# A change to a kernel

A Trainium2 kernel in Tile. Each change is traced through the code before it is run; then its result is given, and at the end why.

## The inputs

From the reference program:

~~~python
D_MODEL = 2048
BATCH = 1
SEQ = 256
DEPTH = 1
HG_HEADS = 8
HG_KDIM = 128
HG_VDIM = 128
HG_QF = HG_HEADS * HG_KDIM
HG_WIDTH = HG_HEADS * HG_VDIM
HG_CHUNK = 64
AT_HEADS = 16
AT_KV_HEADS = 2
AT_HEAD_DIM = 64
AT_GROUP = AT_HEADS // AT_KV_HEADS
AT_WIDTH = AT_HEADS * AT_HEAD_DIM
AT_KV_WIDTH = AT_KV_HEADS * AT_HEAD_DIM
WINDOW = 128
BLOCK = 128
D_FF = 4 * D_MODEL
EPS = 1e-6
SPLIT_SIZES = (HG_QF, HG_QF, HG_WIDTH, HG_WIDTH, AT_WIDTH, AT_KV_WIDTH, AT_KV_WIDTH, D_MODEL, D_MODEL)
D_IN = sum(SPLIT_SIZES)
kernel_name = "hybrid_hgrn2_swa_sink_gated"
_drawn_inputs = setup_inputs
def setup_inputs(seed: int = 0) -> dict:
    key = jax.random.key(seed)
    ks = jax.random.split(key, 14)
    f32 = jnp.float32
    L = DEPTH
    return {
        "x": jax.random.normal(ks[0], (BATCH, SEQ, D_MODEL), f32),
        "norm_mix": 1.0 + 0.1 * jax.random.normal(ks[1], (L, D_MODEL), f32),
        "w_in": jax.random.normal(ks[2], (L, D_MODEL, D_IN), f32) * D_MODEL ** -0.5,
        "lb_logits": 0.5 * jax.random.normal(ks[3], (L, HG_QF), f32),
        "hg_norm": 1.0 + 0.1 * jax.random.normal(ks[4], (L, HG_VDIM), f32),
        "q_norm": 1.0 + 0.1 * jax.random.normal(ks[5], (L, AT_HEAD_DIM), f32),
        "k_norm": 1.0 + 0.1 * jax.random.normal(ks[6], (L, AT_HEAD_DIM), f32),
        "sinks": 0.5 * jax.random.normal(ks[7], (L, AT_HEADS), f32),
        "w_hg_out": jax.random.normal(ks[8], (L, HG_WIDTH, D_MODEL), f32) * HG_WIDTH ** -0.5,
        "w_at_out": jax.random.normal(ks[9], (L, AT_WIDTH, D_MODEL), f32) * AT_WIDTH ** -0.5,
        "w_out": jax.random.normal(ks[10], (L, D_MODEL, D_MODEL), f32) * D_MODEL ** -0.5,
        "norm_ffn": 1.0 + 0.1 * jax.random.normal(ks[11], (L, D_MODEL), f32),
        "w_up": jax.random.normal(ks[12], (L, D_MODEL, D_FF), f32) * D_MODEL ** -0.5,
        "w_down": jax.random.normal(ks[13], (L, D_FF, D_MODEL), f32) * (0.5 * D_FF ** -0.5),
    }
def setup_inputs(seed=0):
    import zlib
    import numpy as np
    out = dict(_drawn_inputs(seed))
    spreads = {}
    factors = {'q_norm': 3.847, 'k_norm': 3.766, 'sinks': 36.931}
    for name, (base, spread) in spreads.items():
        noise = np.random.default_rng([zlib.crc32(name.encode()), seed]).standard_normal(out[name].shape)
        drawn = base * np.exp(spread * noise) if base else spread * noise
        out[name] = __import__('jax').numpy.asarray(drawn.astype(out[name].dtype))
    for name, factor in factors.items():
        out[name] = (out[name] * factor).astype(out[name].dtype)
    return out
~~~

## The kernel

This version passes the check below.

~~~python
import math
from contextlib import ExitStack
import numpy as np
import concourse.bass as bass
import concourse.tile as tile
from concourse import mybir
from concourse._compat import with_exitstack
F32 = mybir.dt.float32
F32R = mybir.dt.float32r
I32 = mybir.dt.int32
AF = mybir.ActivationFunctionType
ALU = mybir.AluOpType
AX = mybir.AxisListType
PSUM = bass.MemoryType.PSUM
P = 128
T = 256
D = 2048
KT = D // P
EPS = 1e-6
HG_HEADS = 8
AT_HEADS = 16
CHUNK = 64
D_FF = 8192
LN2 = math.log(2.0)
N_IN = 74
N_UP = D_FF // P
N_DOWN = 2 * KT * 2
C_ID, C_DIST, C_MASK = 0, 128, 512
R_ONES, R_BLK = 0, 128
C_W = 640
R_W = 256
P_NM, P_NF, P_LB, P_HGN, P_QN, P_KN, P_SINK = 0, 16, 32, 40, 41, 42, 43
P_W = 59
@with_exitstack
def trunk_kernel(
    ctx: ExitStack,
    tc: tile.TileContext,
    x: bass.AP,
    par: bass.AP,
    cst: bass.AP,
    csr: bass.AP,
    w_in: bass.AP,
    w_mix: bass.AP,
    w_out: bass.AP,
    w_up: bass.AP,
    w_down: bass.AP,
    out: bass.AP,
):
    nc = tc.nc
    ctx.enter_context(tc.manual_schedule())
    base = ctx.enter_context(tc.tile_pool(name="base", bufs=1))
    raws = ctx.enter_context(tc.tile_pool(name="raws", bufs=4))
    split = ctx.enter_context(tc.tile_pool(name="split", bufs=3))
    ev = ctx.enter_context(tc.tile_pool(name="ev", bufs=2))
    psm = ctx.enter_context(tc.tile_pool(name="psm", bufs=4, space=PSUM))
    pss = ctx.enter_context(tc.tile_pool(name="pss", bufs=4, space=PSUM))
    chunks = (
        [w_in[i] for i in range(N_IN)]
        + [w_mix[i] for i in range(KT)]
        + [w_out[i] for i in range(KT)]
        + [w_up[i] for i in range(N_UP // 2)]
        + [w_down[i] for i in range(N_DOWN // 2)]
        + [w_up[i] for i in range(N_UP // 2, N_UP)]
        + [w_down[i] for i in range(N_DOWN // 2, N_DOWN)]
    )
    S_MIX = N_IN
    S_OUT = S_MIX + KT
    S_FF = S_OUT + KT
    S_END = len(chunks)
    AHEAD = 3
    N_START = 4
    T_START = 10
    START_LEAD = 4
    params = base.tile([P, P_W], F32, name="params")
    consts = base.tile([P, C_W], F32, name="consts")
    cr = base.tile([P, R_W], F32R, name="cr")
    rstd = base.tile([P, T], F32, name="rstd")
    lb = base.tile([P, HG_HEADS], F32, name="lb")
    omlb = base.tile([P, HG_HEADS], F32, name="omlb")
    kn8 = base.tile([P, 1], F32, name="kn8")
    ident = consts[:, C_ID : C_ID + P]
    ones = cr[:, R_ONES : R_ONES + P]
    blk64 = cr[:, R_BLK : R_BLK + P]
    dist = consts[:, C_DIST : C_DIST + 384]
    mask = consts[:, C_MASK : C_MASK + P].bitcast(I32)
    hgn = params[:, P_HGN : P_HGN + 1]
    qng = params[:, P_QN : P_QN + 1]
    kng = params[:, P_KN : P_KN + 1]
    raw_of, hi_of, lo_of = {}, {}, {}
    def load(i):
        if i < S_END:
            raw_of[i] = raws.tile([P, KT, P], F32, tag="raw", name=f"raw{i}")
            nc.sync.dma_start(raw_of[i], chunks[i])
    def split_hi(h):
        i, q = divmod(h, 2)
        if N_START <= i < S_END:
            hi = hi_of[h] = split.tile([P, 8, P], F32R, tag="hi", bufs=4, name=f"hi{h}")
            nc.scalar.copy(hi, raw_of[i][:, 8 * q : 8 * q + 8, :])
    def split_lo(h):
        i, q = divmod(h, 2)
        if N_START <= i < S_END:
            lo = lo_of[h] = split.tile([P, 8, P], F32R, tag="lo", bufs=3, name=f"lo{h}")
            nc.vector.tensor_sub(lo, raw_of[i][:, 8 * q : 8 * q + 8, :], hi_of[h].bitcast(F32))
    def split_act(dst, src, copy=nc.scalar.copy):
        copy(dst[..., 0, :], src)
        nc.vector.tensor_sub(dst[..., 1, :], src, dst[..., 0, :].bitcast(F32))
    def mm_part(ps, act, k0, hi, lo, first, last):
        n = hi.shape[1]
        for k in range(n):
            nc.tensor.matmul(
                ps,
                lhsT=hi[:, k, :],
                rhs=act[:, k0 + k, :, :].rearrange("p a t -> p (a t)"),
                start=(first and k == 0),
                stop=False,
            )
            nc.tensor.matmul(
                ps[:, T : 2 * T],
                lhsT=lo[:, k, :],
                rhs=act[:, k0 + k, 0, :],
                start=False,
                stop=(last and k == n - 1),
            )
    def psum_main(i):
        return psm.tile([P, 2 * T], F32, tag="mm", name=f"mm{i}")
    def psum_side(n):
        return pss.tile([P, 512], F32, tag="sd", name=n)
    def total(ps, n):
        t = ev.tile([P, T], F32, tag="t", name=f"t{n}")
        s = ev.tile([P, T], F32, tag="s", bufs=3, name=f"s{n}")
        nc.scalar.copy(t, ps[:, T : 2 * T])
        nc.vector.tensor_add(s, ps[:, 0:T], t)
        return s
    def mean_eps(ps, n, v):
        nc.vector.tensor_scalar(v, ps, 1.0 / n, EPS, ALU.mult, ALU.add)
        return v
    def rsqrt_start(v, new, name):
        r, t = new(f"r_{name}"), new(f"t_{name}")
        nc.scalar.activation(r, v, AF.Ln)
        nc.scalar.activation(r, r, AF.Exp, scale=-0.5)
        nc.scalar.activation(t, r, AF.Square)
        return v, r, t
    def rsqrt_finish(v, r, t):
        nc.vector.scalar_tensor_tensor(t, t, -0.5, v, ALU.mult, ALU.mult)
        nc.vector.scalar_tensor_tensor(r, t, 1.5, r, ALU.add, ALU.mult)
        return r
    pools = {}
    def open_pool(name, bufs):
        st = ExitStack()
        pools[name] = (st, st.enter_context(tc.tile_pool(name=name, bufs=bufs)))
        return pools[name][1]
    def close_pool(name):
        pools.pop(name)[0].close()
    pe_side, post = {}, {}
    def at_pe(s, f):
        pe_side.setdefault(s, []).append(f)
    def at_post(s, f):
        post.setdefault(s, []).append(f)
    acts = {}
    def new_act(key, tag):
        acts[key] = base.tile([P, KT, 2, T], F32R, tag=tag, name=key)
        return acts[key]
    hT = new_act("hT", "A")
    xs = base.tile([P, KT, 2, T], F32, tag="C", name="xs")
    xv = xs[:, :, 0, :]
    sqv = xs[:, :, 1, :]
    nc.scalar.preload_act_table(AF.Exp)
    nc.scalar.dma_start(params, par)
    ap_pool = open_pool("aq", 1)
    aqz = ap_pool.tile([P, 8, T], F32, name="aqz")
    akz = ap_pool.tile([P, T], F32, name="akz")
    avz = ap_pool.tile([P, T], F32, name="avz")
    avt = ap_pool.tile([P, 2, P], F32, name="avt")
    start = open_pool("start", 6)
    cr0 = aqz[:, 0, :]
    raw0 = [start.tile([P, KT, P], F32, bufs=1, name=f"raw{i}") for i in range(N_START)]
    def load_x(lo, hi):
        nc.sync.dma_start(xv[:, lo:hi, :], x[:, lo:hi, :])
    def load_w(i, q):
        nc.sync.dma_start(raw0[i][:, 4 * q : 4 * q + 4, :], chunks[i][:, 4 * q : 4 * q + 4, :])
    load_x(0, 1)
    load_w(0, 0)
    load_x(1, 4)
    for i in range(1, N_START):
        load_w(i, 0)
    for q in range(1, 4):
        load_x(4 * q, 4 * q + 4)
        for i in range(N_START):
            load_w(i, q)
    load(N_START)
    load(N_START + 1)
    nc.sync.dma_start(cr0, csr)
    nc.sync.dma_start(consts, cst)
    load(N_START + 2)
    def x_part(lo, hi):
        for k in range(lo, hi):
            g = params[:, P_NM + k : P_NM + k + 1]
            nc.scalar.activation(hT[:, k, 0, :], xv[:, k, :], AF.Copy, scale=g)
            nc.vector.scalar_tensor_tensor(
                hT[:, k, 1, :], xv[:, k, :], g, hT[:, k, 0, :].bitcast(F32), ALU.mult, ALU.subtract
            )
        nc.gpsimd.tensor_mul(sqv[:, lo:hi, :], xv[:, lo:hi, :], xv[:, lo:hi, :])
    units = [(i, q) for q in range(4) for i in range(N_START)]
    start_w = {}
    def start_split(n):
        if n >= len(units):
            return
        i, q = units[n]
        if i == 0 and q > 0:
            x_part(4 * q, 4 * q + 4)
            nc.gpsimd.tensor_add(sqv[:, 0:4, :], sqv[:, 0:4, :], sqv[:, 4 * q : 4 * q + 4, :])
        src = raw0[i][:, 4 * q : 4 * q + 4, :]
        hi = start.tile([P, 4, P], F32R, tag="shi", name=f"shi{n}")
        lo = start.tile([P, 4, P], F32R, tag="slo", name=f"slo{n}")
        nc.scalar.copy(hi, src)
        nc.vector.tensor_sub(lo, src, hi.bitcast(F32))
        start_w[n] = hi, lo
    x_part(0, 1)
    start_split(0)
    x_part(1, 4)
    for n in range(1, START_LEAD):
        start_split(n)
    def fold_squares():
        for n in (2, 1):
            nc.gpsimd.tensor_add(sqv[:, 0:n, :], sqv[:, 0:n, :], sqv[:, n : 2 * n, :])
    def constants():
        nc.vector.tensor_copy(cr, cr0)
        nc.vector.tensor_scalar(kn8, kng, 0.125, None, ALU.mult)
    def lower_bounds():
        logit = params[:, P_LB : P_LB + HG_HEADS]
        nc.vector.tensor_sub(lb, logit, logit)
        nc.scalar.activation(lb, lb, AF.Exp)
        nc.scalar.preload_act_table(AF.Sqrt)
        nc.vector.reciprocal(omlb, lb)
        nc.vector.tensor_mul(lb, lb, omlb)
        nc.vector.tensor_sub(lb, lb, lb)
        nc.vector.tensor_scalar(omlb, lb, -1.0, 1.0, ALU.mult, ALU.add)
    def sums(ps, lhsT, hi, lo):
        nc.tensor.matmul(ps, lhsT=lhsT, rhs=hi, start=True, stop=False)
        nc.tensor.matmul(ps, lhsT=lhsT, rhs=lo, start=False, stop=True)
    def rstd_tile(src, name):
        box = {}
        def parts():
            box["p"] = ev.tile([P, 2, T], F32R, tag="q", bufs=1, name=f"q_{name}")
            split_act(box["p"], src())
        def pe():
            box["ps"] = psum_side(f"ms_{name}")
            sums(box["ps"][:, 0:T], ones, box["p"][:, 0, :], box["p"][:, 1, :])
        def fin():
            v = ev.tile([P, T], F32, tag="t", name=f"v_{name}")
            r = ev.tile([P, T], F32, tag="s", bufs=3, name=f"r_{name}")
            nc.vector.tensor_scalar(v, box["ps"][:, 0:T], 1.0 / D, EPS, ALU.mult, ALU.add)
            nc.scalar.activation(r, v, AF.Sqrt)
            nc.vector.reciprocal(rstd, r)
            nc.vector.tensor_mul(r, rstd, rstd)
            nc.vector.tensor_mul(r, r, v)
            nc.vector.tensor_scalar(r, r, -0.5, 1.5, ALU.mult, ALU.add)
            nc.vector.tensor_mul(rstd, rstd, r)
        return parts, pe, fin
    parts, pe, fin = rstd_tile(lambda: sqv[:, 0, :], "1")
    at_post(2, lower_bounds)
    at_post(8, constants)
    at_post(6, fold_squares)
    at_post(8, parts)
    at_pe(8, pe)
    at_post(9, fin)
    evac = {}
    def evac_z(ps, n, dst):
        s = total(ps, n)
        nc.gpsimd.tensor_mul(dst, s, rstd)
    hg = {}
    def to_hgrn():
        close_pool("start")
        hg["pool"] = hp = open_pool("hg", 1)
        hg["aT"] = [hp.tile([P, 4, P], F32, name=f"aT{i}") for i in range(2)]
        for t in hg["aT"]:
            nc.gpsimd.memset(t, 0.0)
    def group(g):
        b = 8 * g
        H = (2 * g, 2 * g + 1)
        st = {}
        def g2(n):
            return hg["pool"].tile([P, 2, T], F32, tag="g2", bufs=9, name=f"{n}_{g}")
        def g2r(n):
            return hg["pool"].tile([P, 4, P], F32R, tag="g2", bufs=9, name=f"{n}_{g}")
        def zt():
            if "z" not in st:
                st["z"] = hg["pool"].tile([P, 6, T], F32, tag="z", bufs=2, name=f"z_{g}")
            return st["z"]
        def vt():
            if "vT" not in st:
                st["vT"] = hg["pool"].tile([P, 2, T], F32, tag="vT", name=f"vT_{g}")
            return st["vT"]
        for j in range(6):
            evac[b + j] = [(1, 0, lambda ps, n, j=j: evac_z(ps, n, zt()[:, j, :]))]
        for j in range(2):
            evac[b + 6 + j] = [(1, 0, lambda ps, n, j=j: evac_z(ps, n, vt()[:, j, :]))]
        def post_sig():
            z = zt()
            sg = st["sg"] = hg["pool"].tile([P, 4, T], F32, tag="sg", name=f"sg_{g}")
            nc.scalar.activation(z[:, 0:2, :], z[:, 0:2, :], AF.Sigmoid)
            nc.scalar.activation(sg, z[:, 2:6, :], AF.Sigmoid)
        def post_fg():
            z = zt()
            for i, h in enumerate(H):
                nc.vector.tensor_scalar(
                    z[:, i, :], z[:, i, :], omlb[:, h : h + 1], lb[:, h : h + 1], ALU.mult, ALU.add
                )
            small = st["small"] = hg["pool"].tile([P, 2, T], I32, tag="g2", bufs=9, name=f"small_{g}")
            nc.vector.tensor_scalar(small, z[:, 0:2, :], 2.0**-60, None, ALU.is_lt)
        def post_ln():
            fg = zt()[:, 0:2, :]
            lf, lfb = g2("lf"), g2("lfb")
            nc.scalar.activation(lfb, fg, AF.Ln, scale=2.0**62)
            nc.scalar.activation(lf, fg, AF.Ln)
            nc.scalar.preload_act_table_set("natural_log_exp_and_others")
            st.update(lf=lf, lfb=lfb)
        def post_guard():
            z = zt()
            nc.gpsimd.tensor_scalar(st["lfb"], st["lfb"], -62.0 * LN2, None, ALU.add)
            kf = st["kf"] = g2("kf")
            nc.gpsimd.tensor_scalar(kf, z[:, 0:2, :], -1.0, 1.0, ALU.mult, ALU.add)
            nc.gpsimd.tensor_mul(z[:, 2:6, :], z[:, 2:6, :], st["sg"])
        def scan_view():
            return st["lf"].rearrange("p i (c a r) -> p (i c) a r", c=4, a=8)
        def post_pick():
            nc.vector.copy_predicated(st["lf"], st["small"], st["lfb"])
        def post_runs():
            v = scan_view()
            for r in range(1, 8):
                nc.vector.tensor_add(v[:, :, :, r], v[:, :, :, r], v[:, :, :, r - 1])
        def post_scan():
            v = scan_view()
            for a in range(1, 8):
                nc.vector.tensor_add(v[:, :, a, 7], v[:, :, a, 7], v[:, :, a - 1, 7])
            nc.vector.tensor_add(
                v[:, :, 1:8, 0:7], v[:, :, 1:8, 0:7], v[:, :, 0:7, 7:8].broadcast_to([P, 8, 7, 7])
            )
        def chunked(t):
            return t.rearrange("p i (c r) -> p (i c) r", c=4)
        def post_diff():
            c = chunked(st["lf"])
            d1, d2 = st["d1"], st["d2"] = g2("d1"), g2("d2")
            nc.vector.tensor_sub(chunked(d1), c, c[:, :, 31:32].broadcast_to([P, 8, CHUNK]))
            nc.gpsimd.tensor_sub(chunked(d2), c[:, :, 63:64].broadcast_to([P, 8, CHUNK]), c)
        def post_exp1():
            en = st["en"] = g2("en")
            nc.scalar.activation(en, st["d1"], AF.Exp, scale=-1.0)
            nc.scalar.activation(st["d1"], st["d1"], AF.Exp)
        def post_exp2():
            nc.scalar.activation(st["lf"], st["lf"], AF.Exp)
            nc.scalar.activation(st["d2"], st["d2"], AF.Exp)
        def pe9():
            ps = psum_side(f"vtr_{g}")
            for t in range(2):
                for i in range(2):
                    nc.tensor.transpose(
                        ps[:, (2 * t + i) * P : (2 * t + i + 1) * P], st["vT"][:, i, t * P : (t + 1) * P], ident
                    )
            st["ps9"] = ps
        def post9():
            z, kf = zt(), st["kf"]
            q4 = z[:, 2:4, :].rearrange("p i (c r) -> p i c r", c=4)
            k4, grow, rest = (t.rearrange("p i (c r) -> p i c r", c=4) for t in (kf, st["lf"], st["d2"]))
            qq, kk, cross, carry, vtok = (g2(n) for n in ("qq", "kk", "cross", "carry", "vtok"))
            x4 = cross.rearrange("p a (i t c) -> p a i t c", i=2, t=2)
            y4 = carry.rearrange("p a (i t c) -> p a i t c", i=2, t=2)
            nc.vector.tensor_mul(qq, z[:, 2:4, :], st["d1"])
            nc.vector.tensor_mul(kk, kf, st["en"])
            nc.gpsimd.tensor_mul(x4[:, 1], k4[:, :, 0::2, :], rest[:, :, 0::2, :])
            nc.gpsimd.tensor_mul(y4[:, 0, :, 1, :], k4[:, :, 1, :], rest[:, :, 1, :])
            nc.vector.tensor_mul(x4[:, 0], q4[:, :, 1::2, :], grow[:, :, 1::2, :])
            nc.gpsimd.tensor_mul(y4[:, 1, :, 0, :], q4[:, :, 2, :], grow[:, :, 2, :])
            wide = [P, 2, CHUNK]
            nc.gpsimd.tensor_mul(y4[:, 0, :, 0, :], x4[:, 1, :, 0, :], grow[:, :, 1, 63:64].broadcast_to(wide))
            nc.gpsimd.tensor_mul(y4[:, 1, :, 1, :], x4[:, 0, :, 1, :], grow[:, :, 2, 63:64].broadcast_to(wide))
            nc.scalar.copy(vtok.rearrange("p i t -> p (i t)"), st["ps9"])
            st.update(
                qq=qq,
                kk=kk,
                x4=x4,
                y4=carry.rearrange("p a (i c) -> p a i c", i=2),
                vtok=vtok.rearrange("p i (t c) -> p (i t) c", t=2),
            )
        def pe10():
            psk = psum_side(f"kst_{g}")
            psa = psum_side(f"a_{g}")
            x4, y4 = st["x4"], st["y4"]
            for t in range(2):
                for i in range(2):
                    o = (2 * t + i) * P
                    for r in range(2):
                        tok = slice(t * P + r * CHUNK, t * P + (r + 1) * CHUNK)
                        nc.tensor.matmul(
                            psa[r * CHUNK : (r + 1) * CHUNK, o + r * CHUNK : o + (r + 1) * CHUNK],
                            lhsT=st["kk"][:, i, tok],
                            rhs=st["qq"][:, i, tok],
                            start=True,
                            stop=True,
                        )
                    nc.tensor.matmul(
                        psa[0:CHUNK, o + CHUNK : o + P], lhsT=x4[:, 1, i, t, :], rhs=x4[:, 0, i, t, :], start=True, stop=True
                    )
            for i in range(2):
                nc.tensor.transpose(psk[:, i * P : (i + 1) * P], y4[:, 0, i, :], ident)
            st.update(psk=psk, psa=psa)
        def post10():
            aT = hg["aT"][g % 2]
            kst = st["kst"] = hg["pool"].tile([P, 2, P], F32, tag="kst", name=f"kst_{g}")
            nc.scalar.copy(kst, st["psk"][:, 0:T].rearrange("p (n c) -> p n c", n=2))
            psa = st["psa"].rearrange("p (n c) -> p n c", n=4)
            for r in range(2):
                rows, cols = slice(r * CHUNK, (r + 1) * CHUNK), slice(r * CHUNK, P)
                nc.vector.copy_predicated(
                    aT[rows, :, cols],
                    mask[rows, cols].unsqueeze(1).broadcast_to([CHUNK, 4, P - r * CHUNK]),
                    psa[rows, :, cols],
                )
            st["aT"] = aT
        def pe11():
            ps = st["psS"] = psum_side(f"kv_{g}")
            for i in range(2):
                nc.tensor.matmul(
                    ps[:, i * P : (i + 1) * P], lhsT=st["kst"][:, i, :], rhs=st["vtok"][:, i, :], start=True, stop=True
                )
        def post11():
            S = st["S"] = hg["pool"].tile([P, 2, P], F32, tag="S", name=f"S_{g}")
            nc.scalar.copy(S, st["psS"][:, 0:T].rearrange("p (n c) -> p n c", n=2))
        def pe12():
            ps = psum_side(f"o_{g}")
            for i in range(2):
                for t in range(2):
                    o = i * T + t * P
                    nc.tensor.matmul(
                        ps[:, o : o + P],
                        lhsT=st["vtok"][:, 2 * t + i, :],
                        rhs=st["aT"][:, 2 * t + i, :],
                        start=True,
                        stop=t == 0,
                    )
                nc.tensor.matmul(ps[:, o : o + P], lhsT=st["S"][:, i, :], rhs=st["y4"][:, 1, i, :], start=False, stop=True)
            st["pso"] = ps
        def post12():
            o = st["o"] = hg["pool"].tile([P, 2, T], F32, tag="o", name=f"o_{g}")
            sq = st["sq"] = g2("osq")
            hi = st["sqh"] = g2r("osqh")
            ps = st["pso"].rearrange("p (i t) -> p i t", i=2)
            nc.scalar.activation(hi.rearrange("p n c -> p (n c)"), st["pso"], AF.Square)
            nc.vector.tensor_copy(o, ps)
            nc.gpsimd.tensor_mul(sq, o, o)
            nc.gpsimd.tensor_mul(o, o, zt()[:, 4:6, :])
        def post12b():
            lo = st["sql"] = g2r("osql")
            flat = "p i t -> p (i t)"
            nc.vector.tensor_sub(
                lo.rearrange("p n c -> p (n c)"),
                st["sq"].rearrange(flat),
                st["sqh"].rearrange("p n c -> p (n c)").bitcast(F32),
            )
        def pe13():
            ps = psum_side(f"oms_{g}")
            sums(ps, ones, *(st[n].rearrange("p n c -> p (n c)") for n in ("sqh", "sql")))
            st["psn"] = ps
        def post13():
            st["v"] = mean_eps(st["psn"].rearrange("p (i t) -> p i t", i=2), P, g2("ov"))
        def post13b():
            st["r"] = rsqrt_start(st["v"], g2, f"o{g}")
        def post14():
            o = st["o"]
            r = rsqrt_finish(*st["r"])
            nc.vector.scalar_tensor_tensor(o, o, hgn, r, ALU.mult, ALU.mult)
        def post15():
            split_act(acts["oact"][:, 2 * g : 2 * g + 2], st["o"])
        for kind, off, f in (
            (at_post, 13, post_sig),
            (at_post, 14, post_fg),
            (at_post, 15, post_ln),
            (at_post, 16, post_guard),
            (at_post, 17, post_pick),
            (at_post, 18, post_runs),
            (at_post, 19, post_scan),
            (at_post, 20, post_diff),
            (at_pe, 20, pe9),
            (at_post, 21, post_exp1),
            (at_post, 22, post_exp2),
            (at_post, 23, post9),
            (at_pe, 25, pe10),
            (at_post, 26, post10),
            (at_pe, 27, pe11),
            (at_post, 28, post11),
            (at_pe, 29, pe12),
            (at_post, 30, post12),
            (at_post, 31, post12b),
            (at_pe, 32, pe13),
            (at_post, 33, post13),
            (at_post, 34, post13b),
            (at_post, 36, post14),
            (at_post, 37, post15),
        ):
            kind(16 * g + off + (g == 0), f)
    for g in range(4):
        group(g)
    gp = {}
    def to_gates():
        close_pool("hg")
        gp["gates"] = open_pool("gates", 1)
        gp["g"] = gp["gates"].tile([P, 32, T], F32, name="gates_t")
        gp["at"] = open_pool("at", 2)
        gp["kd"] = gp["at"].tile([P, 2, 2, T], F32R, bufs=1, name="kd")
    S_AK, S_AV, S_AQ, S_G = 32, 33, 34, 42
    T_GATES = 91
    evac[S_AK] = [(1, 0, lambda ps, n: evac_z(ps, n, akz))]
    evac[S_AV] = [(1, 0, lambda ps, n: evac_z(ps, n, avz))]
    for j in range(8):
        evac[S_AQ + j] = [(1, 0, lambda ps, n, j=j: evac_z(ps, n, aqz[:, j, :]))]
    def avpe():
        gp["avps"] = psum_side("avps")
        for t in range(2):
            nc.tensor.transpose(gp["avps"][:, t * P : (t + 1) * P], avz[:, t * P : (t + 1) * P], ident)
    def avpost():
        nc.scalar.copy(avt, gp["avps"][:, 0:T].rearrange("p (t d) -> p t d", t=2))
    at_pe(2 * S_AV + 4, avpe)
    at_post(2 * S_AV + 5, avpost)
    def qknorm(s, z, gain, n, name):
        st = {}
        def new(m, dt=F32):
            return hg["pool"].tile([P, 512], dt, tag="g2", bufs=9, name=m)[:, 0:n]
        def a():
            sq, hi = st["sq"], st["hi"] = new(f"nq_{name}"), new(f"nh_{name}", F32R)
            nc.scalar.activation(hi, z, AF.Square)
            nc.gpsimd.tensor_mul(sq, z, z)
        def a2():
            st["lo"] = new(f"nl_{name}", F32R)
            nc.vector.tensor_sub(st["lo"], st["sq"], st["hi"].bitcast(F32))
        def b():
            st["ps"] = psum_side(f"nps_{name}")
            sums(st["ps"][:, 0:n], blk64, st["hi"], st["lo"])
        def c():
            st["v"] = mean_eps(st["ps"][:, 0:n], 64, new(f"nv_{name}"))
        def c2():
            st["r"] = rsqrt_start(st["v"], new, f"n{name}")
        def d():
            r = rsqrt_finish(*st["r"])
            nc.vector.scalar_tensor_tensor(z, z, gain, r, ALU.mult, ALU.mult)
        at_post(s, a)
        at_post(s + 1, a2)
        at_pe(s + 2, b)
        at_post(s + 3, c)
        at_post(s + 4, c2)
        at_post(s + 5, d)
    halves = (slice(0, 64), slice(64, P))
    def stack_k():
        kd = gp["kd"]
        for n, own in enumerate(halves):
            for r in halves:
                nc.scalar.copy(kd[r, n, 0, :], akz[own, :])
        for n, own in enumerate(halves):
            for r in halves:
                nc.vector.tensor_sub(kd[r, n, 1, :], akz[own, :], kd[own, n, 0, :].bitcast(F32))
    qs = {}
    def stack_q(j):
        t = qs[j] = gp["at"].tile([P, 2, T], F32R, tag="qs", bufs=3, name=f"qs_{j}")
        for n, own in enumerate(halves):
            nc.scalar.copy(t[own, n, :], aqz[own, j, :])
        for n, own in enumerate(halves):
            nc.vector.tensor_sub(t[halves[1 - n], n, :], aqz[own, j, :], t[own, n, :].bitcast(F32))
    qknorm(68, akz, kn8, T, "k")
    at_post(T_GATES, stack_k)
    for j, t in enumerate((74, 78, 82, 85)):
        qknorm(t, aqz[:, 2 * j : 2 * j + 2, :].rearrange("p j t -> p (j t)"), qng, 512, f"q{j}")
    def pair(j, s):
        st = {}
        heads = (j, j + 8)
        def pool():
            return gp["at"]
        def a():
            st["ps"] = []
            for n in range(2):
                ps = psum_side(f"s_{j}_{n}")
                kd = gp["kd"]
                for m in range(2):
                    nc.tensor.matmul(
                        ps[:, P : P + T], lhsT=qs[j][:, n, P:T], rhs=kd[:, n, m, :], start=m == 0, stop=m == 1
                    )
                for m in range(2):
                    nc.tensor.matmul(
                        ps[:, 0:P], lhsT=qs[j][:, n, 0:P], rhs=kd[:, n, m, 0:P], start=m == 0, stop=m == 1
                    )
                st["ps"].append(ps)
        def a2():
            sc = pool().tile([P, 2, 384], F32, tag="sc", name=f"sc_{j}")
            mx = pool().tile([P, 2, 2], F32, tag="mx", name=f"mx_{j}")
            for n, h in enumerate(heads):
                nc.vector.scalar_tensor_tensor(
                    sc[:, n, :],
                    dist,
                    float(np.float32(2.0 ** (-8.0 * (h + 1.0) / AT_HEADS))),
                    st["ps"][n][:, 0:384],
                    ALU.mult,
                    ALU.add,
                )
            nc.vector.tensor_reduce(mx[:, :, 0:1], sc[:, :, 0:P], AX.X, ALU.max)
            nc.vector.tensor_reduce(mx[:, :, 1:2], sc[:, :, P:384], AX.X, ALU.max)
            for n, h in enumerate(heads):
                nc.vector.tensor_scalar(
                    mx[:, n, :], mx[:, n, :], params[:, P_SINK + h : P_SINK + h + 1], -1.0, ALU.max, ALU.mult
                )
            st.update(sc=sc, mx=mx)
        def b():
            sc, mx = st["sc"], st["mx"]
            sm = pool().tile([P, 2, 2], F32, tag="sm", name=f"sm_{j}")
            es = pool().tile([P, 2, 2], F32, tag="es", name=f"es_{j}")
            for n, h in enumerate(heads):
                for q, sl in enumerate((slice(0, P), slice(P, 384))):
                    nc.scalar.activation(
                        sc[:, n, sl], sc[:, n, sl], AF.Exp, bias=mx[:, n, q : q + 1], accum_out=sm[:, n, q : q + 1]
                    )
                nc.scalar.activation(es[:, n, :], mx[:, n, :], AF.Exp, bias=params[:, P_SINK + h : P_SINK + h + 1])
            st.update(sm=sm, es=es)
        def b2():
            sc, sm = st["sc"], st["sm"]
            nc.vector.tensor_add(sm, sm, st["es"])
            nc.vector.reciprocal(sm, sm)
            for n in range(2):
                nc.gpsimd.tensor_scalar(sc[:, n, 0:P], sc[:, n, 0:P], sm[:, n, 0:1], None, ALU.mult)
                nc.scalar.activation(sc[:, n, P:384], sc[:, n, P:384], AF.Copy, scale=sm[:, n, 1:2])
        def c():
            st["pt"] = []
            for n in range(2):
                ps = psum_side(f"pt_{j}_{n}")
                for m in range(3):
                    nc.tensor.transpose(
                        ps[:, m * P : (m + 1) * P], st["sc"][:, n, m * P : (m + 1) * P], ident
                    )
                st["pt"].append(ps)
        def c2():
            pT = pool().tile([P, 2, 384], F32, tag="pT", bufs=1, name=f"pT_{j}")
            nc.scalar.copy(pT[:, 0, :], st["pt"][0][:, 0:384])
            nc.vector.tensor_copy(pT[:, 1, :], st["pt"][1][:, 0:384])
            st["pT"] = pT
        def d():
            ps = psum_side(f"po_{j}")
            for n in range(2):
                r = slice(64 * n, 64 * n + 64)
                nc.tensor.matmul(ps[r, 0:T], lhsT=avt[:, 0, r], rhs=st["pT"][:, n, 0:T], start=True, stop=False)
            for n in range(2):
                r = slice(64 * n, 64 * n + 64)
                nc.tensor.matmul(ps[r, P:T], lhsT=avt[:, 1, r], rhs=st["pT"][:, n, T:384], start=False, stop=True)
            st["po"] = ps
        def d2():
            split_act(acts["oact"][:, 8 + j], st["po"][:, 0:T])
        at_post(s - 1, lambda: stack_q(j))
        at_pe(s, a)
        at_post(s + 1, a2)
        at_post(s + 2, b)
        at_post(s + 3, b2)
        at_pe(s + 5, c)
        at_post(s + 6, c2)
        at_pe(s + 8, d)
        at_post(s + 9, d2)
    for j in range(8):
        pair(j, 93 + 6 * j)
    S_SIG = 73
    def evac_gate(ps, n):
        i = n - S_G
        dst = gp["g"][:, i, :]
        evac_z(ps, n, dst)
        if n >= S_SIG:
            nc.scalar.activation(dst, dst, AF.Sigmoid)
    for i in range(32):
        evac[S_G + i] = [(1, 0, evac_gate)]
    def sig_batch(lo, hi):
        v = gp["g"][:, lo:hi, :]
        nc.scalar.activation(v, v, AF.Sigmoid)
    nb = S_SIG - S_G
    at_post(2 * S_SIG, lambda: close_pool("at"))
    for q in range(4):
        lo, hi = nb * q // 4, nb * (q + 1) // 4
        at_post(2 * S_SIG + q, lambda lo=lo, hi=hi: sig_batch(lo, hi))
    def evac_mix(j):
        y = {}
        def branch(b):
            def f(ps, n):
                y[b] = total(ps, f"{n}_{b}")
                nc.gpsimd.tensor_mul(y[b], y[b], gp["g"][:, 16 * b + j, :])
                if b:
                    nc.gpsimd.tensor_add(y[0], y[0], y[1])
            return f
        return [(0, 0, branch(0)), (1, 0, branch(1)), (1, 1, lambda ps, n: split_act(acts["mixT"][:, j], y[0]))]
    for j in range(KT):
        evac[S_MIX + j] = evac_mix(j)
    def open_ff():
        close_pool("gates")
        close_pool("aq")
        p = open_pool("ff", 1)
        gp["x2"] = p.tile([P, KT, T], F32, name="x2")
        acts["h2"] = p.tile([P, KT, 2, T], F32R, name="h2")
        gp["acc"] = p.tile([P, T], F32, name="acc")
        gp["sq"] = p.tile([P, T], F32, name="sqt")
        for q in range(4):
            nc.sync.dma_start(gp["x2"][:, 4 * q : 4 * q + 4, :], x[:, 4 * q : 4 * q + 4, :])
    def add_out(ps, j):
        xj = gp["x2"][:, j, :]
        nc.vector.tensor_add(xj, xj, ps[:, T : 2 * T])
        nc.vector.tensor_add(xj, xj, ps[:, 0:T])
    def next_act(j):
        xj = gp["x2"][:, j, :]
        g = params[:, P_NF + j : P_NF + j + 1]
        h2 = acts["h2"]
        nc.scalar.activation(h2[:, j, 0, :], xj, AF.Copy, scale=g)
        nc.vector.scalar_tensor_tensor(
            h2[:, j, 1, :], xj, g, h2[:, j, 0, :].bitcast(F32), ALU.mult, ALU.subtract
        )
        if j == 0:
            nc.gpsimd.tensor_mul(gp["acc"], xj, xj)
        else:
            nc.gpsimd.tensor_mul(gp["sq"], xj, xj)
            nc.gpsimd.tensor_add(gp["acc"], gp["acc"], gp["sq"])
    for j in range(KT):
        evac[S_OUT + j] = [
            (1, 0, lambda ps, n, j=j: add_out(ps, j)),
            (1, 1, lambda ps, n, j=j: next_act(j)),
        ]
    parts, pe, fin = rstd_tile(lambda: gp["acc"], "2")
    at_post(2 * S_FF + 1, parts)
    at_pe(2 * S_FF + 1, pe)
    at_post(2 * S_FF + 2, fin)
    def evac_up(k):
        box = {}
        def f(ps, n):
            box["s"] = s = total(ps, n)
            nc.vector.scalar_tensor_tensor(s, s, 0.0, rstd, ALU.max, ALU.mult)
        def q(ps, n):
            nc.scalar.activation(box["s"], box["s"], AF.Square)
            split_act(acts[f"u{k // 16}"][:, k % 16], box["s"], nc.gpsimd.tensor_copy)
        return [(1, 0, f), (1, 1, q)]
    def evac_down(j, half):
        def f(ps, n):
            add_out(ps, j)
            if half == 1:
                nc.sync.dma_start(out[:, j, :], gp["x2"][:, j, :])
        return [(1, 0, f)]
    jobs = []
    for i in range(N_IN):
        jobs.append(("one", lambda: hT, evac[i]))
    for i in range(KT):
        jobs.append(("mix", lambda: acts["oact"], evac[S_MIX + i]))
    for i in range(KT):
        jobs.append(("one", lambda: acts["mixT"], evac[S_OUT + i]))
    for half in range(2):
        for k in range(32):
            jobs.append(("one", lambda: acts["h2"], evac_up(k)))
        for j in range(KT):
            jobs.append(("d0", lambda: acts["u0"], None))
            jobs.append(("d1", lambda: acts["u1"], evac_down(j, half)))
    assert len(jobs) == S_END
    fresh = {8: [("oact", "C")], S_MIX + 1: [("mixT", "A")], S_FF + 1: [("u0", "A"), ("u1", "C")]}
    due = {}
    def finish(ef, half, tick, ps, i):
        for which, delay, f in ef or ():
            if which == half:
                due.setdefault(tick + delay, []).append(lambda f=f: f(ps, i))
    ps = None
    start_ps = []
    for tick in range(2 * S_END + 2):
        i, odd = divmod(tick, 2)
        if not odd:
            if i >= N_START:
                load(i + AHEAD)
            for key, tag in fresh.get(i, ()):
                new_act(key, tag)
        if tick == 2 * N_START:
            to_hgrn()
        if tick == T_GATES:
            to_gates()
        if tick == 2 * S_OUT + 1:
            open_ff()
        split_hi(tick + 3)
        split_lo(tick + 2)
        for f in due.pop(tick, ()):
            f()
        if i < N_START:
            for n in (2 * tick, 2 * tick + 1):
                j, q = units[n]
                if q == 0:
                    start_ps.append(psum_main(j) if j < 2 else psum_side(f"mm{j}"))
                mm_part(start_ps[j], hT, 4 * q, *start_w.pop(n), q == 0, q == 3)
                start_split(n + START_LEAD)
                if q == 3:
                    finish(jobs[j][2], 1, T_START + j // 2, start_ps[j], j)
        elif i < S_END:
            kind, act, ef = jobs[i]
            if kind == "mix" or (kind != "d1" and not odd):
                ps = psum_main(tick)
            first = kind == "mix" or (kind != "d1" and not odd)
            last = kind == "mix" or (kind != "d0" and odd == 1)
            mm_part(ps, act(), 8 * odd, hi_of.pop(tick), lo_of.pop(tick), first, last)
            t0 = tick + 1 + 2 * (i == S_FF)
            if i < N_START + 4:
                t0 = max(t0, T_START + i // 2)
            if i >= S_G:
                t0 = max(t0, T_GATES + i - S_G)
            finish(ef, odd, t0, ps, i)
        for f in post.get(tick, []):
            f()
        for f in pe_side.get(tick, []):
            f()
    close_pool("ff")
_PROGRAM_INPUTS = ("xT", "par", "cst", "csr", "w_in_t", "w_mix_t", "w_out_t", "w_up_t", "w_down_t")
def _constants():
    c = np.zeros((P, C_W), np.float32)
    r = np.zeros((P, R_W), np.float32)
    i = np.arange(P)
    s, q = i[:, None], i[None, :]
    same = (s // CHUNK) == (q // CHUNK)
    neg = np.float32(-3.0e38)
    own = np.where(s >= q, -(s - q), neg)
    prev = np.where(q > s, -(s + P - q), neg)
    c[:, C_ID : C_ID + P] = np.eye(P, dtype=np.float32)
    c[:, C_DIST : C_DIST + P] = own
    c[:, C_DIST + P : C_DIST + 2 * P] = prev
    c[:, C_DIST + 2 * P : C_DIST + 3 * P] = own
    c[:, C_MASK : C_MASK + P] = s <= q
    r[:, R_ONES : R_ONES + P] = 1.0
    r[:, R_BLK : R_BLK + P] = same
    return c, r
def _tiles(w):
    k, f = w.shape
    return np.ascontiguousarray(w.reshape(k // P, P, f // P, P).transpose(2, 1, 0, 3))
def _layout(inputs):
    g = {n: np.asarray(v) for n, v in inputs.items()}
    x = g["x"].reshape(T, D)
    xT = np.ascontiguousarray(x.reshape(T, KT, P).transpose(2, 1, 0))
    par = np.empty((P, P_W), np.float32)
    par[:, P_NM : P_NM + KT] = g["norm_mix"].reshape(KT, P).T
    par[:, P_NF : P_NF + KT] = g["norm_ffn"].reshape(KT, P).T
    par[:, P_LB : P_LB + HG_HEADS] = g["lb_logits"].reshape(HG_HEADS, P).T
    par[:, P_HGN] = g["hg_norm"].reshape(P)
    par[:, P_QN] = np.tile(g["q_norm"].reshape(64), 2)
    par[:, P_KN] = np.tile(g["k_norm"].reshape(64), 2)
    par[:, P_SINK : P_SINK + AT_HEADS] = g["sinks"].reshape(1, AT_HEADS)
    perm = np.concatenate(
        [np.concatenate([np.arange(64 * j, 64 * j + 64), np.arange(64 * (j + 8), 64 * (j + 8) + 64)]) for j in range(8)]
    )
    o_q, o_f, o_i, o_g, o_aq, o_ak, o_av, o_hg = 0, 1024, 2048, 3072, 4096, 5120, 5248, 5376
    order = []
    for gr in range(4):
        for o in (o_f, o_q, o_g, o_i):
            order.append(np.arange(o + 256 * gr, o + 256 * gr + 256))
    order.append(np.arange(o_ak, o_ak + 128))
    order.append(np.arange(o_av, o_av + 128))
    order.append(o_aq + perm)
    order.append(np.arange(o_hg, o_hg + 4096))
    order = np.concatenate(order)
    w_in_t = _tiles(g["w_in"].reshape(D, -1)[:, order])
    w_mix = np.concatenate([g["w_hg_out"].reshape(1024, D), g["w_at_out"].reshape(1024, D)[perm]], axis=0)
    w_down = g["w_down"].reshape(2, 2, KT, P, KT, P)
    w_down_t = np.ascontiguousarray(w_down.transpose(0, 4, 1, 3, 2, 5)).reshape(N_DOWN, P, KT, P)
    cst, csr = _constants()
    return {
        "xT": xT,
        "par": par,
        "cst": cst,
        "csr": csr,
        "w_in_t": w_in_t,
        "w_mix_t": _tiles(w_mix),
        "w_out_t": _tiles(g["w_out"].reshape(D, D)),
        "w_up_t": _tiles(g["w_up"].reshape(D, D_FF)),
        "w_down_t": w_down_t,
    }
def kernel(**inputs):
    import concourse.bacc as _bacc
    from concourse.bass_utils import run_bass_kernel_spmd as _run
    arrays = _layout(inputs)
    nc = _bacc.Bacc("TRN2", target_bir_lowering=False, num_devices=1)
    args = [
        nc.dram_tensor(n, arrays[n].shape, mybir.dt.from_np(arrays[n].dtype), kind="ExternalInput").ap()
        for n in _PROGRAM_INPUTS
    ]
    out = nc.dram_tensor("outT", (P, KT, T), F32, kind="ExternalOutput").ap()
    with tile.TileContext(nc) as tc:
        trunk_kernel(tc, *args, out)
    r = _run(nc, [arrays], core_ids=[0])
    o = r.results[0]["outT"]
    return np.ascontiguousarray(o.transpose(2, 1, 0)).reshape(1, T, D)
~~~

## The check

Each version is built for the chip and then run in the instruction-level simulator with its race detector on. The run must end, and the outputs must be finite and agree with the reference within bounds. A version can fail by a data race, a semaphore race, a deadlock, NaN or inf, wrong values, a read of memory that it has not written, or a refusal by the build. The simulator fills memory that was never written with NaN and refuses most reads of bytes that still belong to an earlier tile. Tile gives a tile its slot at its first write; tiles of one tag take their slots in the order in which the code first writes them, while other ready work may be reordered; a deadlock over slots is found when the kernel is built. The race detector takes semaphore waits and drains, with what follows from them, as order. Queue order serves between TensorE's matmuls and transposes, except in the row-tile case below; on another engine it does not order a compute instruction's write after an earlier compute instruction's read, whatever the distance. It also counts as data races, when nothing orders them, two engines on one PSUM bank and 32-partition quadrant, reads included; two matmuls from different row tiles of one tiling mode into one bank and quadrant; and two Pool instructions in which different Q7 cores both read or both write the same 16 partitions, the cores being counted from each operand's start partition. A wait on an engine's compute instruction covers its earlier compute instructions. Most reads of SBUF or PSUM bytes last written under another tensor's name are refused, padding included.

## Change 1, to the kernel above

~~~diff
--- before.py
+++ after.py
@@ -36,6 +36,7 @@
     ctx: ExitStack,
     tc: tile.TileContext,
     x: bass.AP,
+    x_tok: bass.AP,
     par: bass.AP,
     cst: bass.AP,
     csr: bass.AP,
@@ -163,7 +164,7 @@
     hT = new_act("hT", "A")
     xs = base.tile([P, KT, 2, T], F32, tag="C", name="xs")
     xv = xs[:, :, 0, :]
-    sqv = xs[:, :, 1, :]
+    xtok = xs[:, :, 1, :]
     nc.scalar.preload_act_table(AF.Exp)
     nc.scalar.dma_start(params, par)
     ap_pool = open_pool("aq", 1)
@@ -188,9 +189,11 @@
         for i in range(N_START):
             load_w(i, q)
     load(N_START)
-    load(N_START + 1)
     nc.sync.dma_start(cr0, csr)
     nc.sync.dma_start(consts, cst)
+    for t in range(2):
+        nc.sync.dma_start(xtok[:, 8 * t : 8 * t + 8, :], x_tok[t].rearrange("p (m c) -> p m c", m=8))
+    load(N_START + 1)
     load(N_START + 2)
     def x_part(lo, hi):
         for k in range(lo, hi):
@@ -199,7 +202,6 @@
             nc.vector.scalar_tensor_tensor(
                 hT[:, k, 1, :], xv[:, k, :], g, hT[:, k, 0, :].bitcast(F32), ALU.mult, ALU.subtract
             )
-        nc.gpsimd.tensor_mul(sqv[:, lo:hi, :], xv[:, lo:hi, :], xv[:, lo:hi, :])
     units = [(i, q) for q in range(4) for i in range(N_START)]
     start_w = {}
     def start_split(n):
@@ -208,7 +210,6 @@
         i, q = units[n]
         if i == 0 and q > 0:
             x_part(4 * q, 4 * q + 4)
-            nc.gpsimd.tensor_add(sqv[:, 0:4, :], sqv[:, 0:4, :], sqv[:, 4 * q : 4 * q + 4, :])
         src = raw0[i][:, 4 * q : 4 * q + 4, :]
         hi = start.tile([P, 4, P], F32R, tag="shi", name=f"shi{n}")
         lo = start.tile([P, 4, P], F32R, tag="slo", name=f"slo{n}")
@@ -220,9 +221,6 @@
     x_part(1, 4)
     for n in range(1, START_LEAD):
         start_split(n)
-    def fold_squares():
-        for n in (2, 1):
-            nc.gpsimd.tensor_add(sqv[:, 0:n, :], sqv[:, 0:n, :], sqv[:, n : 2 * n, :])
     def constants():
         nc.vector.tensor_copy(cr, cr0)
         nc.vector.tensor_scalar(kn8, kng, 0.125, None, ALU.mult)
@@ -257,13 +255,38 @@
             nc.vector.tensor_scalar(r, r, -0.5, 1.5, ALU.mult, ALU.add)
             nc.vector.tensor_mul(rstd, rstd, r)
         return parts, pe, fin
-    parts, pe, fin = rstd_tile(lambda: sqv[:, 0, :], "1")
+    sm = base.tile([P, 4, 2], F32, name="sm1")
+    dg = base.tile([P, 2, 2, P], F32R, name="dg1")
+    rps = []
+    def squares(t):
+        part = xtok[:, 8 * t : 8 * t + 8, :]
+        nc.scalar.activation(part, part, AF.Square, accum_out=sm[:, 3, t : t + 1])
+    def norm_tok():
+        v, r, q, w = (sm[:, i, :] for i in range(4))
+        nc.vector.tensor_scalar(v, w, 1.0 / D, EPS, ALU.mult, ALU.add)
+        nc.scalar.activation(q, v, AF.Sqrt)
+        nc.vector.reciprocal(r, q)
+        nc.vector.tensor_mul(q, r, r)
+        nc.vector.tensor_mul(q, q, v)
+        nc.vector.tensor_scalar(q, q, -0.5, 1.5, ALU.mult, ALU.add)
+        nc.vector.tensor_mul(r, r, q)
+        for t in range(2):
+            nc.scalar.activation(dg[:, 0, t, :], ident, AF.Copy, scale=r[:, t : t + 1])
+            nc.vector.scalar_tensor_tensor(
+                dg[:, 1, t, :], ident, r[:, t : t + 1], dg[:, 0, t, :].bitcast(F32), ALU.mult, ALU.subtract
+            )
+    def norm_pe():
+        rps.append(psum_side("rstd1"))
+        sums(rps[0][:, 0:T], ones, *(dg[:, a].rearrange("p t c -> p (t c)") for a in range(2)))
+    def norm_post():
+        nc.scalar.copy(rstd, rps[0][:, 0:T])
     at_post(2, lower_bounds)
-    at_post(8, constants)
-    at_post(6, fold_squares)
-    at_post(8, parts)
-    at_pe(8, pe)
-    at_post(9, fin)
+    at_post(5, lambda: squares(0))
+    at_post(6, lambda: squares(1))
+    at_post(7, constants)
+    at_post(8, norm_tok)
+    at_pe(9, norm_pe)
+    at_post(10, norm_post)
     evac = {}
     def evac_z(ps, n, dst):
         s = total(ps, n)
@@ -806,7 +829,7 @@
         for f in pe_side.get(tick, []):
             f()
     close_pool("ff")
-_PROGRAM_INPUTS = ("xT", "par", "cst", "csr", "w_in_t", "w_mix_t", "w_out_t", "w_up_t", "w_down_t")
+_PROGRAM_INPUTS = ("xT", "x_tok", "par", "cst", "csr", "w_in_t", "w_mix_t", "w_out_t", "w_up_t", "w_down_t")
 def _constants():
     c = np.zeros((P, C_W), np.float32)
     r = np.zeros((P, R_W), np.float32)
@@ -859,6 +882,7 @@
     cst, csr = _constants()
     return {
         "xT": xT,
+        "x_tok": np.ascontiguousarray(x.reshape(2, P, D)),
         "par": par,
         "cst": cst,
         "csr": csr,
~~~

### Trace

1. The hunks in order.
   - A new DRAM argument `x_tok`, [2, 128, 2048].
   - `sqv` becomes `xtok`, the same half of `xs` (tag "C", [128, 16, 256]).
   - `load(5)` moves behind the `csr`, `consts` and two new `x_tok` DMAs.
   - The Pool squares, their adds and `fold_squares` are removed.
   - New base tiles: `sm` [128, 4, 2] and `dg` [128, 2, 2, 128] F32R.
   - New functions `squares`, `norm_tok`, `norm_pe` and `norm_post`, with one side PSUM tile `rstd1`.
   - The tick table changes: `constants` moves from 8 to 7. `parts` at 8, `pe` at 8 and `fin` at 9 become `norm_tok` at 8, `norm_pe` at 9 and `norm_post` at 10.
   - `_PROGRAM_INPUTS` and `_layout` gain `x_tok`, in the same position as the argument.

2. The new DMAs. `x_tok[t]` is [128, 2048], and the rearrange with m=8 gives [128, 8, 256]. The destination `xtok[:, 8 * t : 8 * t + 8, :]` is [128, 8, 256], with a contiguous 1 KiB last run and partitions in dim 0. Halves t=0 and t=1 cover slices 0..7 and 8..15. These bytes belong to `xs`, and no other instruction now writes them before `squares`. Shapes and names agree.

3. Load order. `raws` has four slots, and the early loads are 4, 5 and 6, so moving `load(5)` needs no slot that is not free. Loop loads start at i=4 with `load(7)`, which takes the fourth slot. `split_hi(tick + 3)` reaches h=8 (chunk 4) at tick 5 and h=10 (chunk 5) at tick 7, both after their loads in code. No cycle forms here.

4. Are the squares written before they are read? `squares(0)` at post 5 and `squares(1)` at post 6 write `sm[:, 3, 0:1]` and `sm[:, 3, 1:2]` through `accum_out`. The activation works in place on [128, 8, 256], that is 2048 values per token, which matches `1.0 / D`. `norm_tok` at post 8 reads `w = sm[:, 3, :]`, which is full by then. Rows q, r and v are each written before use. The step is v·(1/√v)² → -0.5·+1.5 → times r, the Newton step of the old `fin`.

5. Diagonals and sums. `dg[:, 0, t]` is ident scaled per partition by r, and `dg[:, 1, t]` is the residue, the same hi/lo pattern as elsewhere. `ident` comes from `consts`, loaded by DMA ahead of the loop. `ones` is in `cr`, written by `constants` at post 7 from `cr0`, itself filled by the `csr` DMA. `sums` gives ones^T·diag(r): column t·128+c holds r of that token on every partition. The right value reaches PSUM.

6. PSUM slots. `psum_side` has four slots. `mm2` and `mm3` hold two until tick 11, and `rstd1` takes a third at pe 9. The main tag holds mm0, mm1, then tick 8 and tick 10 tiles: four of four. The tick-12 tile needs mm0, whose evacuation stands at tick 10. ScalarE reading PSUM in `norm_post` is legal. Two matmuls into one bank, first with start, is one accumulation group.

7. Space at its likely peak, with the `start` pool open, in bytes per partition.
   - base: 236 + 2560 + 1024 + 1024 + 32 + 32 + 4 + 65536 = 70448, plus 32 + 2048 new = 72528.
   - raws 32768; split 16384 + 12288 = 28672; ev 2048 + 3072 + 2048 = 7168; aq 8192 + 3·1024 = 11264.
   - start: 4·8192 + 6·2048 + 6·2048 = 57344.

   The sum is 209744, against about 208 KiB = 212992, as the Trainium skill's SBUF page gives the usable size. Padding of small tiles to 32 bytes adds under 100. Later, hg is 45056, gates plus at about 52.4 K, and ff 51200 without aq, each below 57344. It fits.

8. The consumers of `rstd`. `evac_z` runs `nc.gpsimd.tensor_mul(dst, s, rstd)`. When is the first one? At ticks 0..7, `units` n = 2·tick and 2·tick+1 run. n=12 and 13 (j=0, 1; q=3) come at tick 6, n=14 and 15 (j=2, 3) at tick 7. Each calls `finish(jobs[j][2], 1, T_START + j // 2, ...)`, with T_START = 10. The evac entry is `(1, 0, ...)`, delay 0. So `due[10]` holds j=0 and j=1, and `due[11]` holds j=2 and j=3.

9. Order inside a tick. The loop body runs `split_hi`, `split_lo`, then `for f in due.pop(tick, ()): f()`, then the matmuls, then `for f in post.get(tick, [])`, then `pe_side`. At tick 10 both `evac_z` calls are therefore emitted before `norm_post`, whose `nc.scalar.copy(rstd, rps[0][:, 0:T])` is at post 10. Previously `fin` at post 9 wrote `rstd` one tick earlier, ahead of `due[10]`.

10. Could anything else have filled `rstd`, or could dependency tracking move the copy ahead? The only other writer is the second `fin`, from `rstd_tile(..., "2")`, at post 2·S_FF + 2, far later. `fin` of the first is no longer scheduled. Dependencies follow emission order, so the copy after the multiply is a write after a read: Tile would hold the copy behind the multiplies. The multiplies have no producer to wait on, and `rstd` has not even had its first write at that point. They touch bytes that this kernel never wrote under that name.

11. Remaining places. `at_pe(9)` follows post 9, and `norm_post` needs it only at post 10. `xs` loses its last readers at post 6, and "oact" takes tag "C" at tick 16. `post` 2 sets the Sqrt table and `AF.Sqrt` follows in post 8. Nothing fails there.

12. Weighing. The only fault found is the first two `evac_z` calls reading `rstd` one phase before its first write. It is certain on every schedule, as emission order fixes it. The forecast is a refused read of never-written memory at the Pool multiply of tick 10; NaN in `z_0` would be its consequence, and a refusal at the build over an unplaced tile is a smaller possibility.

Verdict before the run: it reads memory that it has not written, or goes out of bounds (chance of passing: 3 in 100).

### Result

The version read memory that it had not written, or went out of bounds.

~~~text
RuntimeError: Attempt to read data for sbuf tensor rstd_78 (id: 9) accessed memory that's uninitialized
~~~

## Trying a fix

Steps 8 to 10 found this fault: the sbuf tensor `rstd_78` (id: 9) of the message is `rstd`, which both `evac_z` calls of `due[10]` read before `norm_post` at post 10. The write must come by post 9, so its sums must be emitted at tick 8.

~~~diff
--- before.py
+++ after.py
@@ -286,6 +286,6 @@
     at_post(7, constants)
     at_post(8, norm_tok)
-    at_pe(9, norm_pe)
-    at_post(10, norm_post)
+    at_pe(8, norm_pe)
+    at_post(9, norm_post)
     evac = {}
     def evac_z(ps, n, dst):
~~~

Within a tick `post` runs before `pe_side`, so `norm_tok` at post 8 precedes `norm_pe` at pe 8, and the copy at post 9 precedes `due[10]`. `rstd1` still takes the third of four side slots, and no tile grows. What remains is a hidden fault in code downstream of the stop, or in the `accum_out` sum over a three-dimensional operand, whose values no run has yet confirmed. That is a small risk. Chance of passing: 90 in 100.

The patched version passed the check.

The run confirms that the reordered copy clears the refusal and that the values agree; the patched version was not run on a chip. The patch cures the fault and keeps the change, but gives up the tick between `norm_tok` and `norm_pe`. "must come by post 9" and "must be emitted at tick 8" are too strong: `norm_pe` could stand in post 9 ahead of `norm_post`, or `T_START` could be 11; neither was run.

## Why change 1 failed

The rule is the code's emission order, since Tile draws its dependencies from it: a read emitted before the first write of a tile has no producer to wait for. In the kernel before the change, `at_post(9, fin)` put the write one tick ahead of the first multiplies.

On a chip (not run) nothing would order the copy first, so the projections of chunks 0 and 1 would be scaled by whatever SBUF held: wrong values.

The trace in hindsight. The forecast was right. Steps 8 and 9 decided it, and step 10 rules out another writer and any dependency that would move the copy ahead. The byte total of 209744, the PSUM slot count and the load order recount as written. The message settles the doubt left in step 12 between a build refusal and a read of unwritten memory. The patched version differs only in two lines of the tick table, so the unchanged loads, shapes and pools of steps 2, 3 and 7 also passed in the simulator.

To carry over. When a change moves the producer of a shared tile to a later tick of a hand-written schedule, find the earliest tick of any consumer and check the order inside that tick: here `due` entries are emitted before `post` entries, so a write at post 10 comes after a read due at 10.
